# A change to a kernel

A Trainium2 kernel in raw Bass. Each change is traced through the code before it is run; then its result is given, and at the end why.

## The inputs

From the reference program:

~~~python
D_MODEL = 1024
BATCH = 1
SEQ = 256
DEPTH = 1
PLE_DIM = 256
D_FF = 2816
FFN_RES_WEIGHT = 0.5
NORM_EPS = 1e-6
Q_BLOCK = 128
MLA_HEADS = 8
MLA_NOPE = 64
MLA_ROPE = 32
MLA_QK = MLA_NOPE + MLA_ROPE
MLA_V = 64
Q_LORA = 384
KV_LORA = 256
ROPE_BASE = 10000.0
SB_HEADS = 8
SB_HEAD_DIM = 64
SB_WIDTH = SB_HEADS * SB_HEAD_DIM
MLA_WIDTH = MLA_HEADS * MLA_V
COL_CQ = Q_LORA
COL_CKV = KV_LORA
COL_KROPE = MLA_ROPE
COL_SB = 3 * SB_WIDTH
COL_GATES = 2 * D_MODEL
IN_COLS = COL_CQ + COL_CKV + COL_KROPE + COL_SB + COL_GATES
SPLITS = list(np.cumsum([COL_CQ, COL_CKV, COL_KROPE, COL_SB])[:])
DEPTH_2 = 2
N_A_LAYERS = DEPTH_2 // 2
N_B_LAYERS = DEPTH_2 - N_A_LAYERS
N_HEADS = 16
HEAD_DIM = 64
N_KV_GROUPS = 4
HEADS_PER_GROUP = N_HEADS // N_KV_GROUPS
D_FF_2 = 4 * D_MODEL
CONV_WIDTH = 3
CMP_BLOCK = 32
CMP_STRIDE = 16
SEL_BLOCK = 64
SEL_TOP_N = 16
WINDOW = 512
PHI_HIDDEN = 256
N_BUCKETS = 32
MAX_DISTANCE = 128
EPS = 1e-6
NEG_INF = -1e30
FORCED_SCORE = 1e9
def setup_inputs(seed=0):
    out = dict(first_inputs(seed))
    for name, value in second_inputs(seed + 1).items():
        if name != "x":
            out[name + "_2"] = value
    return out
def setup_inputs(seed=0):
    import zlib
    import numpy as np
    out = dict(_drawn_inputs(seed))
    spreads = {}
    factors = {'ffn1_norm': 5.319,
     'mix_norm': 4.787,
     'q_latent_norm': 8.0,
     'kv_latent_norm': 8.0,
     'q_head_norm': 8.0,
     'k_head_norm': 8.0,
     'ffn2_norm': 16.116,
     'ple_norm': 200.0,
     'kv_norm_2': 10.466,
     'cmp_pe_k_2': 200.0,
     'cmp_pe_v_2': 155.781,
     'rel_bias_2': 9.742,
     'norm_mix_2': 3.404,
     'norm_mlp_2': 8.0,
     'p': 5.334,
     'w_ple_gate': 7.445,
     'w_ple_proj': 5.198}
    for name, (base, spread) in spreads.items():
        noise = np.random.default_rng([zlib.crc32(name.encode()), seed]).standard_normal(out[name].shape)
        drawn = base * np.exp(spread * noise) if base else spread * noise
        out[name] = __import__('jax').numpy.asarray(drawn.astype(out[name].dtype))
    for name, factor in factors.items():
        out[name] = (out[name] * factor).astype(out[name].dtype)
    return out
~~~

## The kernel

This version passes the check below. Parts that the changes do not touch are left out, as marked.

~~~python
from contextlib import ExitStack
import numpy as np
import concourse.bass as bass
from concourse import mybir
F32 = mybir.dt.float32
F32R = mybir.dt.float32r
BF16 = mybir.dt.bfloat16
I32 = mybir.dt.int32
ALU = mybir.AluOpType
ACT = mybir.ActivationFunctionType
AX = mybir.AxisListType
P = 128
S = 256
D = 1024
KT = D // P
# ... lines 16 to 19 left out
RING = 3
CH = 2048
HEADS, NOPE, ROPE = 8, 64, 32
QK = NOPE + ROPE
NCMP = S // 16 - 1
NVALID0 = 7
G_HEADS = 16
PAIRS = G_HEADS // 2
# ... lines 28 to 30 left out
UPDATES = 4
# ... lines 32 to 36 left out
C, _at = {}, 0
for _name, _n in _sizes:
    C[_name] = _at
# ... lines 40 to 62 left out
_const = [("ident", 128), ("tri", 128), ("sb_neg", 384), ("mla_neg", 256), ("bucket", 384),
          ("pick", 63), ("pick_two", 63), ("of_keys", 128), ("inv_freq", 1), ("turn", 1), ("shift", 1),
          ("sign", 1), ("has_any", 1)]
CN, _at = {}, 0
for _name, _n in _const:
    CN[_name] = _at
# ... lines 69 to 76 stand in the diff
SECOND, _at = {}, 0
for _name in ("ffn1", "ffn2", "mlp0", "mlp1"):
    SECOND[_name] = _at
    _at += UPS[_name] + KT
ENDS = {"ffn1": 0, "ffn2": KT - 1}
SLOTS = (2, 0, 1)
DOWN_BANKS = (6, 0, 1, 2, 3, 0, 1, 2)
UPD = {"ffn1": 0, "mix": 8, "ffn2": 12, "ple": 20, "mix0": 24, "mlp0": 28, "kv": 36, "mlp1": 40, "final": 48}
# ... lines 85 to 96 left out
        self.eng, self.sem, self.n = eng, sem, 0
# ... lines 98 to 102 left out
    def done(self, ins):
        self.inc(ins)
        self.wait()
def program(nc, x_t, p_t, positions, weights, small, consts, rel_bias, bias_rows, bias_skew, out):
    with ExitStack() as ctx:
        def sb(name, shape, dt=F32):
            return ctx.enter_context(nc.sbuf_tensor(name, shape, dt))
        def sem(name):
            return ctx.enter_context(nc.semaphore(name))
        bank = ctx.enter_context(nc.psum_tensor("bank", [P, 8, 512], F32))
# ... lines 113 to 117 left out
        x_hl = sb("x_hl", [P, KT, 2, S], F32R)
        nsa_t = nc.alloc_sbuf_tensor_at("nsa_t", [P, 2, 2, 768], F32, offset=x_at)
        nsa_p = nc.alloc_sbuf_tensor_at("nsa_p", [P, 2, S], F32, offset=x_at + 2 * 2 * 768 * 4)
        out_g = nc.alloc_sbuf_tensor_at("out_g", [P, KT, S], F32, offset=x_at)
        over = nc.sbuf_base
        gate_or_bias = sb("gate_or_bias", [P, 16, S])
        heads = sb("heads", [P, 16, S])
# ... lines 125 to 130 stand in the diff
        x_h, x_l = x_hl[:, :, 0, :], x_hl[:, :, 1, :]
        y_h, y_l = y_hl[:, :, 0, :], y_hl[:, :, 1, :]
        blk_v = nc.alloc_sbuf_tensor_at("blk_v", [P, 16, 2, 64], F32R, offset=nc.sbuf_base)
# ... lines 134 to 141 left out
        mv = sb("mv", [P, 2, 512])
# ... lines 143 to 152 left out
        hi_split, lo_split, chunk_used = sem("hi_split"), sem("lo_split"), sem("chunk_used")
# ... lines 154 to 158 left out
        setup = sem("setup")
# ... lines 160 to 163 left out
        acc_ready, h_upd, drained = sem("acc_ready"), sem("h_upd"), sem("drained")
# ... lines 165 to 170 left out
        r_head, bc_ready, normed, k_raw, kr_ready, kr_done = (
            sem("r_head"), sem("bc_ready"), sem("normed"), sem("k_raw"), sem("kr_ready"), sem("kr_done"))
        m_scores, m_max, m_exp, m_prob, m_pt, m_ptc, m_pv = (
            sem("m_scores"), sem("m_max"), sem("m_exp"), sem("m_prob"), sem("m_pt"), sem("m_ptc"), sem("m_pv"))
        s_z, s_abs, s_min, s_ln, s_l, s_e, s_x, s_a, s_pv = (
# ... lines 176 to 181 stand in the diff
        gates_done, ple_raw, g_raw = sem("gates_done"), sem("ple_raw"), sem("g_raw")
# ... lines 183 to 185 left out
        q_done, g_sig = sem("q_done"), sem("g_sig")
# ... lines 187 to 197 left out
            return par[:, SM[name] + i:SM[name] + i + n]
# ... lines 199 to 204 stand in the diff
        x_hf, x_lf = x_hlf[:, 0:KT * S], x_hlf[:, KT * S:2 * KT * S]
        by_l = lambda ap: ap.rearrange("p (l n) -> p l n", l=16)
        phi_second, phi_sum = second[0:60, 0, :, :], second[0:60, 1, :, :]
        two = lambda ap: ap.rearrange("p (a b) -> p a b", a=2)
        r_two = r_sb[:, :].rearrange("p (a b) -> p a b", a=1).to_broadcast([P, 2, S])
        m_p = [x_flat[:, 384 * i:384 * i + 384] for i in range(2)]
        m_t = [x_flat[:, 768 + 384 * i:1152 + 384 * i] for i in range(2)]
# ... lines 212 to 218 stand in the diff
        cmp_hid = sv[:, 0, 0:240].rearrange("p (w k n) -> p w k n", w=2, k=2)
# ... lines 220 to 226 left out
        c_t = y_flat[:, 1024:2048]
# ... lines 228 to 231 left out
        z_bank = (1, 3)
        sb_q, sb_k = y_f[:, 0:4, :], y_f[:, 4:8, :]
# ... lines 234 to 239 left out
        def n_parts(k):
            t, e = k // 2, k % 2
            far, own = n_far[t % 3][:, 512 * e:512 * e + 512], n_own[t % 3][:, 256 * e:256 * e + 256]
# ... lines 243 to 254 left out
        def _(sp):
# ... lines 256 to 272 left out
            sp.wait_ge(stored, 16 * UPDATES)
        @block.gpsimd
        def _(pool):
            for n, (t, value) in enumerate(((ones[:, :], 1.0), (zeros[:, :], 0.0), (v_pad[:, :, :], 0.0),
                                            (relb[32:33, :], NEG), (rope_query[0:64, :], 1.0))):
                if n >= 1:
                    pool.wait_ge(setup, n)
                nc.gpsimd.memset(t, value).then_inc(setup, 1)
            pool.wait_ge(setup, 5)
            def low(stage):
                b = HID[stage]
                for j in range(UPS[stage]):
                    pool.wait_ge(hid_hi, b + j + 1)
                    if stage in ("ffn1", "ffn2"):
                        at, src = slice(j, j + 1), hid_f[:, 0:1, :]
                    else:
                        at, src = slice(2 * j, 2 * j + 2), hid_f[:, :, :]
# ... lines 290 to 295 stand in the diff
            pool.dma_start(bass.AP(tensor=bias_skew, offset=0, ap=[[P * SKEW, G_HEADS], [SKEW, P], [1, LINE]]),
                           bass.AP(tensor=bias_rows, offset=0, ap=[[LINE, G_HEADS], [0, P], [1, LINE]])
# ... lines 298 to 303 left out
            low("mlp0")
            pool.wait_ge(chunk_used, C["mlp0"] + 2 * MF)
            toeplitz = bass.AP(tensor=bias_skew, offset=P - 1, ap=[[LINE, P], [P * SKEW, G_HEADS], [1, S]])
            pool.dma_start(gate_or_bias[:, :, :], toeplitz).then_inc(bias_in, 16)
            pool.wait_ge(bias_in, 16)
            pool.wait_ge(op_lo, PC["mix1"] + 1)
# ... lines 310 to 315 stand in the diff
                n_scaled(nc.gpsimd, t, 0).then_inc(n_own_done, 1)
# ... lines 317 to 319 left out
        def _(act):
# ... lines 321 to 348 left out
            def rsqrt(name, rows=slice(0, P), load=True):
# ... lines 350 to 353 left out
                nc.scalar.activation(t_exp[rows, :], t_a[rows, :], ACT.Exp, scale=-0.5).then_inc(r0_ready, 1)
            def operand(name, dst, free=None, chunks=()):
                for j in range(4):
                    if j < len(chunks):
                        nxt(chunks[j])
                    act.wait_ge(h_upd, UPD[name] - UPDATES + j + 1)
# ... lines 360 to 539 left out
            ups("ffn2")
# ... lines 541 to 569 left out
            ups("mlp0")
# ... lines 571 to 619 left out
            def n_copies(t):
# ... lines 621 to 624 left out
                if t % 2 == 0:
                    act.wait_ge(n_pt, 2 * t + 2)
                    nc.scalar.activation(nsa_t[:, t % 2, :, 512:768], two(bank[:, 7, :]), ACT.Copy).then_inc(n_ptx, 1)
            def v_in(w):
                act.wait_ge(chunk_used, C["v_att"] + w + 1)
                for t in range(2):
                    nc.scalar.activation((n_vs, n_vw)[w][:, t, :], bank[:, 6 + w, t * 256:t * 256 + 256], ACT.Copy,
                                         scale=r_tok[:, 0, t:t + 1]).then_inc(v_done, 1)
# ... lines 633 to 635 left out
            v_in(0)
            nxt(C["v_att"])
            for q in range(2):
                c = c_p[:, q, :, :, 0:c_n[q]]
                act.wait_ge(c_sub, q + 1)
# ... lines 641 to 650 stand in the diff
                if t < PAIRS:
                    n_exps(2 * t + 1)
                if t == 2:
                    act.wait_ge(c_pt, 1)
                    nc.scalar.activation(c_t[:, 512:1024], bank[:, 1, :], ACT.Copy).then_inc(c_ptc, 1)
# ... lines 656 to 664 left out
        def _(dve):
# ... lines 666 to 687 left out
            def mean_square(name, ss, width=D):
                dve.wait_ge(ss_ready, NO[name] + 1)
                V.tensor_scalar(t_m[:, :], ss, 1.0 / width, EPS, ALU.mult, ALU.add).then_inc(ms_ready, 1)
# ... lines 691 to 693 left out
            def newton(name, r_out, last=None):
# ... lines 695 to 702 left out
                else:
                    ins.then_inc(last, 1)
# ... lines 705 to 719 left out
                if j == 3:
                    V.tensor_tensor(sq[:, 0, :], sq[:, 0, :], sq[:, 1, :], ALU.add).then_inc(sum_ready, 1)
# ... lines 722 to 736 stand in the diff
                        nxt(c + j)
# ... lines 738 to 740 left out
            def factor(name, bk=SUMS):
                rsqrt(name, bank[:, bk, 0:S], r_out=r_sb[:, :])
# ... lines 743 to 881 left out
            for j in range(3):
                dve.wait_ge(chunk_used, C["latent"] + j + 1)
                b = two(bank[:, TURN + j, :])
                if j < 2:
                    V.tensor_tensor(lat_raw[:, 2 * j:2 * j + 2, :], b, r_two, ALU.mult).then_inc(drained, 1)
                else:
                    V.tensor_tensor(lat_raw[:, 4, :], b[:, 0, :], r_sb[:, :], ALU.mult)
                    V.tensor_tensor(k_rs, b[:, 1, :], r_sb[:, :], ALU.mult).then_inc(drained, 1)
# ... lines 890 to 899 left out
            for j in range(4):
# ... lines 901 to 908 stand in the diff
            nxt(C["sb_v"])
# ... lines 910 to 933 left out
            def keys_in(t):
                b = two(bank[:, 4 + t, :])
                dve.wait_ge(sq_ready, SQ["head"] + t + 6)
                for e in range(2):
                    k = heads[0:NOPE, 8 + 4 * t + e:8 + 4 * t + e + 3:2, :]
                    rows = slice(64 * e, 64 * e + 64)
# ... lines 940 to 942 left out
            def normed_keys(p):
                dve.wait_ge(bc_ready, p // 2 + 1)
                y = heads[:, 8 + 2 * p:10 + 2 * p, :]
                V.tensor_tensor(y, y, two(bank[:, key_bank[p], :]), ALU.mult).then_inc(normed, 1)
# ... lines 947 to 958 left out
            for t in range(2):
                V.tensor_scalar(mv[:, t, :], bank[:, 2 + t, :], r_tok[:, 1, t:t + 1], None, ALU.mult).then_inc(qk_raw, 1)
# ... lines 961 to 1045 left out
            ups("ffn2")
# ... lines 1047 to 1065 left out
            sum_tiles("mix0")
# ... lines 1067 to 1109 left out
            ups("mlp0")
# ... lines 1111 to 1114 left out
            def raw_in(w):
                dve.wait_ge(chunk_used, C["kv_raw"] + w + 1)
                V.tensor_tensor(kv_f[w][:, :, :], two(bank[:, TURN + w, :]), r_two, ALU.mult).then_inc(kv_done, 1)
            def blocks(w, halves):
                dve.wait_ge(kv_done, w + 1)
                pe = col("pe_k" if w == 0 else "pe_v", 0, 16)
                for half in halves:
                    for e in range(2):
                        rows = slice(64 * half, 64 * half + 64)
                        src = kv_f[w][64 * e:64 * e + 64, :, :].rearrange("p a (n l) -> p l a n", l=16)
                        dst = y_flat[rows, 960 * w:960 * w + 960].rearrange("p (l g n) -> p l g n", l=16, g=4)
                        V.tensor_tensor(dst[:, :, e:4:2, :], src[:, :, :, half:half + NCMP],
                                        pe[rows, :].rearrange("p (l a n) -> p l a n", a=1, n=1).to_broadcast(
                                            [64, 16, 2, NCMP]), ALU.add).then_inc(blk_ready, 1)
            def keys_in(w):
                dve.wait_ge(chunk_used, C["k_att"] + w + 1)
                V.tensor_tensor((n_ks, n_kw)[w], two(bank[:, (6, 0)[w], :]), r_two, ALU.mult).then_inc(kv_done, 1)
# ... lines 1132 to 1147 left out
            def query(j):
                dve.wait_ge(chunk_used, NSA_Q[j] + 1)
                V.scalar_tensor_tensor(out=n_q[:, 2 * j:2 * j + 2, :], in0=two(bank[:, NSA_Q_BANK[j], :]),
                                       scalar=0.125, in1=r_two, op0=ALU.mult, op1=ALU.mult).then_inc(q_done, 1)
# ... lines 1152 to 1158 left out
            query(1)
# ... lines 1160 to 1169 stand in the diff
                                ALU.add).then_inc(phi_full, 1)
            def phi_silu(w):
# ... lines 1172 to 1179 stand in the diff
                    dve.wait_ge(half_hi, 1)
                else:
                    dve.wait_ge(hi_split, c + 1)
                a = slice(1024 * half, 1024 * half + 1024)
# ... lines 1184 to 1189 stand in the diff
            phi_silu(1)
# ... lines 1191 to 1213 left out
            def n_copies(t):
# ... lines 1215 to 1218 left out
                if t % 2 == 1:
                    V.tensor_copy(nsa_t[:, t % 2, :, 512:768], two(bank[:, 7, :])).then_inc(n_ptx, 1)
            dve.wait_ge(phi_t, 1)
            V.tensor_copy(sv[:, 0, 0:240], bank[:, 0, 0:240]).then_inc(phi_hid, 1)
            query(3)
# ... lines 1224 to 1226 left out
            for e in range(2):
                rows = slice(64 * e, 64 * e + 64)
# ... lines 1229 to 1237 stand in the diff
            nxt(NSA_Q[3])
# ... lines 1239 to 1245 stand in the diff
                bs = gate_or_bias[:, :, first:256:16].rearrange("p (g t) n -> p t g n", g=4)
# ... lines 1247 to 1258 left out
            for q in range(2):
                g0 = nsa_g[:, q, 0:48:3].rearrange("p (g t) -> p t g", g=4)
# ... lines 1261 to 1264 left out
            def merged(m):
                lo(y_l[:, 2 * m:2 * m + 2, :], two(bank[:, m % 2, :]), y_h[:, 2 * m:2 * m + 2, :])
            for t in range(2, PAIRS + 2):
# ... lines 1268 to 1273 left out
                if t == PAIRS:
                    dve.wait_ge(n_fac, PAIRS)
                    n_scaled(V, PAIRS - 1, 0).then_inc(n_last, 1)
                    n_scaled(V, PAIRS - 1, 1).then_inc(n_last, 1)
# ... lines 1278 to 1281 left out
                if t == 2:
                    dve.wait_ge(c_pt, 1)
                    V.tensor_copy(c_t[:, 0:512], bank[:, 0, :]).then_inc(c_ptc, 1)
# ... lines 1285 to 1295 left out
            for j in range(UPDATES):
                y = out_g[:, 2 * j:2 * j + 2, :]
                V.tensor_tensor(y, y, r_two, ALU.mult).then_inc(y_ready, 1)
        @block.tensor
        def _(pe):
            mm = nc.tensor.matmul
            def product(out_, s, c, m, x, start, stop, **kw):
                mm(out_, w_hi[:, s, c:c + m], x[:, 0, :], start=start, stop=False, **kw)
                mm(out_, w_hi[:, s, c:c + m], x[:, 1, :], start=False, stop=False, **kw)
                return mm(out_, w_lo[:, s, c:c + m], x[:, 0, :], start=False, stop=stop, **kw)
            def wide(out_, s, c, m, x, start, stop):
                kw = dict(skip_group_check=True)
                mm(out_, w_hi[:, s, c:c + m], x, start=start, stop=False, **kw)
                return mm(out_[:, 0:S], w_lo[:, s, c:c + m], x[:, 0, :], start=False, stop=stop, **kw)
            def arrived(count):
                pe.wait_ge(lo_split, count)
            def pair(s, bk, x, pieces=None):
                if pieces is None:
                    for t in range(2):
                        for k in range(KT):
                            last = product(bank[:, bk, t * S:(t + 1) * S], s, k * 256 + t * P, P, x[:, k, :, :],
                                           k == 0, k == KT - 1)
                    return last
                n = NP[pieces]
                for p in range(n):
                    pe.wait_ge(op_lo, PC[pieces] + p + 1)
                    for t in range(2):
                        for k in range(KT // n * p, KT // n * (p + 1)):
# ... lines 1324 to 1329 stand in the diff
                    for j in range(2):
                        if a == 0:
                            arrived(c + j + 1)
                        for p in range(a, b):
                            if j == 0:
# ... lines 1335 to 1343 stand in the diff
                                between()
            def up(s, slot, x, pieces=None, first=False):
                if pieces is None:
                    for t in range(2):
                        for k in range(KT):
                            last = wide(bank[:, 2 * slot + t, :], s, k * 256 + t * P, P, x[:, k, :, :], k == 0,
# ... lines 1350 to 1352 left out
                for p in range(n):
# ... lines 1354 to 1359 left out
                    for t in range(2):
                        for k in range(KT // n * p, KT // n * (p + 1)):
                            last = wide(bank[:, 2 * slot + t, :], s, k * 256 + t * P, P, x[:, k, :, :], k == 0,
                                        k == KT - 1)
                return last
            def up_halves(slot, x):
                for half in range(2):
# ... lines 1367 to 1370 left out
                    for t in range(2):
                        for k in range(KT // 2 * half, KT // 2 * (half + 1)):
# ... lines 1373 to 1380 stand in the diff
                        o = bk(t)
                        a, b = x[:, k, 0, tok], x[:, k, 1, tok]
                        wh, wl = w_hi[:, s, c:c + width], w_lo[:, s, c:c + width]
                        kw = dict(skip_group_check=True)
                        mm(o, a, wh, start=first and n == 0, stop=False, **kw)
                        mm(o, a, wl, start=False, stop=False, **kw)
                        ins = mm(o, b, wh, start=False, stop=last_ and n == len(kts) - 1, **kw)
                return ins
            def sum_squares(count, bk=SUMS, tile=0):
                pe.wait_ge(sum_ready, count)
                mm(bank[:, bk, 0:S], ones[:, :], sq[:, tile, :], start=True, stop=True).then_inc(ss_ready, 1)
# ... lines 1392 to 1398 left out
            def feed_forward(stage, x, norm_no):
                c0, b, nf = C[stage], HID[stage], TILES[stage]
                upd = {"ffn1": UPD["mix"], "ffn2": UPD["ple"], "mlp0": UPD["kv"], "mlp1": UPD["final"]}[stage] - KT
                for j in range(UPS[stage]):
                    first = c0 + j == 0
# ... lines 1404 to 1409 left out
                    else:
                        up((c0 + j) % RING, SLOTS[j % 3], x, stage if j == 0 else None, first).then_inc(chunk_used, 1)
                    if j == (1 if stage == "ffn1" else 0):
                        sum_squares(norm_no)
                for i in range(KT * nf):
# ... lines 1415 to 1420 left out
                    if f == 0 and o >= 5:
                        pe.wait_ge(h_upd, upd + o - 3)
# ... lines 1423 to 1430 left out
            def project(name, banks, x, piece, waits=None):
# ... lines 1432 to 1477 left out
            last.then_inc(k_raw, 1)
            kw = dict(skip_group_check=True)
            for hd in range(8):
                if hd % 2 == 0:
                    pe.wait_ge(sq_ready, SQ["head"] + hd // 2 + 2)
                rows = slice(32 * (hd % 2), 32 * (hd % 2) + 32)
                mm(bank[rows, SUMS, 0:S], cst("pick", 32, 31 - hd // 2), sq[:, hd, :], start=hd < 2, stop=hd >= 6, **kw)
            pe.wait_ge(sq_ready, SQ["head"] + 7)
            for o in range(4):
                rows = slice(64 + 32 * (o % 2), 96 + 32 * (o % 2))
                mm(bank[rows, SUMS, 0:S], cst("pick_two", 32, 31 - 2 * (o // 2)), x_f[:, o, :], start=o < 2, stop=o >= 2, **kw)
            mm(bank[:, SUMS, S:2 * S], con[64:96, CN["of_keys"]:CN["of_keys"] + P], x_f[64:96, 4, :], start=True,
               stop=True, **kw).then_inc(ss_ready, 1)
# ... lines 1491 to 1493 left out
            def gate_steps(a, b):
                for n in range(a, b):
# ... lines 1496 to 1498 left out
                    if t == 0 and k == 0:
# ... lines 1500 to 1502 left out
                        if j >= 2:
                            pe.wait_ge(drained, DRAIN["gates"] + j - 1)
                    last = product(bank[:, 6 + j % 2, t * S:(t + 1) * S], c % RING, k * 256 + t * P, P, x_hl[:, k, :, :], k == 0, k == KT - 1)
                    if t == 1 and k == KT - 1:
                        last.then_inc(chunk_used, 1)
# ... lines 1508 to 1523 left out
            pe.wait_ge(rq_done, 2)
# ... lines 1525 to 1544 stand in the diff
                    gate_steps(16, 32)
                if hd >= 1:
                    g = hd - 1
                    r = slice(64 * (g % 2), 64 * (g % 2) + 64)
# ... lines 1549 to 1551 left out
                    mm(e[:, 128:256], ones[:, :], s_lm[:, 256:384], start=False, stop=True, **kw).then_inc(s_e, 1)
# ... lines 1553 to 1560 left out
                    cols = slice(g * 64, g * 64 + 64)
# ... lines 1562 to 1570 left out
                    mm(om[:, 128:256], mv[:, 1, cols], mt[:, 256:384], start=False, stop=True, **kw).then_inc(m_pv, 2)
                    mm(os[:, 128:256], sv[:, 1, cols], sp_[:, 256:384], start=False, stop=True, **kw).then_inc(s_pv, 1)
            gate_steps(124, 128)
            for half in range(2):
                for w in range(2):
# ... lines 1576 to 1578 left out
                    for o in range(4):
                        dst = bank[:, 4 * half + 2 * w + o // 2, (o % 2) * S:(o % 2) * S + S]
                        for k in range(4):
# ... lines 1582 to 1591 stand in the diff
            sum_squares(6, 3)
            arrived(C["ple_proj"] + 1)
            for o in range(KT):
                for k in range(2):
                    last = product(bank[:, 4 + o // 2, (o % 2) * S:(o % 2) * S + S], C["ple_proj"] % RING,
                                   k * D + o * P, P, x_hl[:, k, :, :], k == 0, k == 1)
            last.then_inc(chunk_used, 1)
            for j in range(1, 4):
                arrived(PLE_GATE[j] + 1)
                if j == 3:
# ... lines 1602 to 1608 stand in the diff
                for j in range(3):
                    arrived(i * 3 + (c + j + 1))
# ... lines 1611 to 1620 stand in the diff
            c = C["kv_raw"] + 1
            arrived(c + 1)
            pair(c % RING, TURN + 1, x_hl).then_inc(chunk_used, 1)
            project("k_att", [6, 0], x_hl, None)
            transposed_factors(2, r_sb)
            T = nc.tensor.transpose
            kw = dict(skip_group_check=True)
            def query(j):
                c = NSA_Q[j]
                arrived(c + 1)
                pair(c % RING, NSA_Q_BANK[j], y_hl, "mix1" if j == 0 else None).then_inc(chunk_used, 1)
            def n_score(t):
                if t >= 1:
                    pe.wait_ge(n_max, 2 * t)
                j = t // 4
                def piece(e, o, tok, keys):
                    r = slice(64 * e, 64 * e + 64)
                    return mm(o, n_q[r, t, tok], heads[r, keys[0], keys[1]], start=True, stop=True, **kw)
                q0, q1 = slice(0, 128), slice(128, 256)
                sel, win = (8 + j, slice(0, 256)), (10 + j, slice(0, 256))
                near = (slice(8 + j, 12, 2), slice(0, 128))
                piece(0, bank[:, 4, 0:256], q0, near).then_inc(n_near, 1)
                piece(1, bank[:, 3, 0:256], q1, sel)
                piece(0, bank[:, 2, 0:256], q1, sel)
                piece(1, bank[:, 3, 256:512], q1, win)
                piece(0, bank[:, 2, 256:512], q1, win).then_inc(n_scores, 1)
                pe.wait_ge(n_near, t + 1)
                piece(1, bank[:, 4, 256:512], q0, near).then_inc(n_scores, 1)
# ... lines 1649 to 1666 left out
            def n_out(t):
# ... lines 1668 to 1670 left out
                if t >= 4 and t % 2 == 0:
                    pe.wait_ge(op_lo, PC["o_nsa"] + t // 2 - 1)
# ... lines 1673 to 1679 stand in the diff
                            mm(o, n_vs[:, 0, cols], nt[:, 0:256], start=True, stop=False, **kw)
# ... lines 1681 to 1687 stand in the diff
                            ins = mm(o[:, 128:256], n_vw[:, 1, cols], nt[:, 640:768], start=False, stop=True, **kw)
                ins.then_inc(n_pv, 1)
            query(0)
            c = C["nsa_gate"]
            arrived(c + 1)
            for k in range(KT):
                both = w_hi[:, c % RING, P * k:P * k + P]
                mm(bank[:, 2, 0:S], both, y_h[:, k, :], start=k == 0, stop=False)
                last = mm(bank[:, 2, 0:S], both, y_l[:, k, :], start=False, stop=k == KT - 1)
            last.then_inc(chunk_used, 1)
# ... lines 1698 to 1704 left out
            def compress(w):
                pe.wait_ge(op_lo, PC["blk_k"] + w + 1)
                for half in range(2):
                    c = PHI[2 * w + half]
                    arrived(c + 1)
                    for l in range(8):
# ... lines 1711 to 1714 left out
                        last = mm(o, both, wl, start=False, stop=half == 1 and l == 7)
                    last.then_inc(chunk_used, 1)
            pe.wait_ge(setup, 7)
# ... lines 1718 to 1720 left out
            pe.wait_ge(g_sig, 1)
# ... lines 1722 to 1731 left out
            for g in range(4):
                e = g % 2
                for k in range(2):
                    at = 256 + (g // 2) * 16
                    mm(bank[64 * e:64 * e + 64, 0, at:at + NCMP],
                       col("phi_k2", k * 64, 64), cmp_hid[:, 0, k, g * NCMP:(g + 1) * NCMP],
                       start=k == 0, stop=k == 1, **kw)
            for g in range(4):
                for k in range(2):
# ... lines 1741 to 1753 stand in the diff
                at = (t % 4) * 128 + (t // 4) * 64
                for q in range(2):
                    o = bank[:, q, at:at + 64].rearrange("p (e n) -> p e n", e=2)[:, :, 0:c_n[q]]
# ... lines 1757 to 1763 stand in the diff
                    arrived(c + 1)
# ... lines 1765 to 1776 stand in the diff
                    out_piece(0, 0)
                if t == 2:
                    pe.wait_ge(v_done, 4)
                if t - 2 < PAIRS:
# ... lines 1781 to 1799 left out
                out_piece(j, 3)
# ... lines 1801 to 1807 stand in the diff
            for n in range(4):
# ... lines 1809 to 1814 left out
    def put(name, a, row=0):
# ... lines 1816 to 1852 left out
    def rows(a, kt=None):
# ... lines 1854 to 1967 left out
~~~

## The check

Each version is built for the chip and then run in the instruction-level simulator with its race detector on. The run must end, and the outputs must be finite and agree with the reference within bounds. A version can fail by a data race, a semaphore race, a deadlock, NaN or inf, wrong values, a read of memory that it has not written, or a refusal by the build. The simulator fills memory that was never written with NaN and refuses most reads of bytes that still belong to an earlier tile.

## Change 1, to the kernel above

~~~diff
--- before.py
+++ after.py
@@ -69,8 +69,8 @@
     _at += _n
 N_CONST = _at
 ACC, TURN, SUMS = 0, 4, 7
-OUT_BANKS = (0, 1, 2, 3)
-NSA_OUT_BANKS = (4, 3, 2, 0)
+OUT_BANKS = ((0, 1), (2, 1), (6, 1), (0, 0))
+NSA_OUT_BANKS = ((3, 1), (6, 1), (0, 1), (2, 0))
 HID = {"ffn1": 0, "ffn2": FF, "mlp0": 2 * FF, "mlp1": 2 * FF + MF}
 UPS = {"ffn1": FF, "ffn2": FF, "mlp0": MF, "mlp1": MF}
 TILES = {"ffn1": FF, "ffn2": FF, "mlp0": 2 * MF, "mlp1": 2 * MF}
@@ -125,6 +125,8 @@
         f_at = nc.sbuf_base
         x_f, y_f = sb("x_f", [P, KT, S]), sb("y_f", [P, KT, S])
         blk_k = nc.alloc_sbuf_tensor_at("blk_k", [P, 16, 2, 64], F32R, offset=f_at)
+        sb_odd = [nc.alloc_sbuf_tensor_at(f"sb_odd{i}", [P, 2, S], F32, offset=nc.sbuf_base + (5 + 2 * i) * 2 * S * 4)
+                  for i in range(2)]
         y_hl = sb("y_hl", [P, KT, 2, S], F32R)
         hidden = nc.alloc_sbuf_tensor_at("hidden", [P, 2 * MF, 2, S], F32R, offset=over)
         second = sb("second", [P, 2, 2, S])
@@ -176,6 +178,7 @@
             sem("s_z"), sem("s_abs"), sem("s_min"), sem("s_ln"), sem("s_l"), sem("s_e"), sem("s_x"), sem("s_a"),
             sem("s_pv"))
         merged_done = sem("merged_done")
+        masks = sem("masks")
         ple_sig = sem("ple_sig")
         bias_ready, bias_out, bias_in = sem("bias_ready"), sem("bias_out"), sem("bias_in")
         bias_mm = sem("bias_mm")
@@ -199,6 +202,7 @@
         def cst(name, n, i=0):
             return con[:, CN[name] + i:CN[name] + i + n]
         ident = cst("ident", P)
+        halves = lambda b, a: bank[:, b[0]:b[0] + b[1] + 1:b[1], a * S:a * S + S]
         flat = lambda t: t[:, :, :].rearrange("p a b -> p (a b)")
         x_flat, sq_flat, y_flat = flat(x_f), flat(sq), flat(y_f)
         x_hlf = x_hl[:, :, :, :].rearrange("p a b c -> p (a b c)")
@@ -212,7 +216,7 @@
         s_t1 = x_flat[:, 1536:1920]
         s_t2, s_m, s_lm = (sq_flat[:, 384 * i:384 * i + 384] for i in range(3))
         s_p = [sq_flat[:, 1152 + 384 * i:1536 + 384 * i] for i in range(2)]
-        v_cmp = mv[:, 0, 0:64]
+        v_cmp = mv[:, 0, 0:256]
         c_stat = mv[:, 1, 160:288].rearrange("p (a q h) -> p a q h", a=4, q=2)
         k_cmp = mv[:, 1, 0:64].rearrange("p (j e n) -> p j e n", j=2, e=2)
         nsa_g = mv[:, 1, 64:160].rearrange("p (a b) -> p a b", a=2)
@@ -290,6 +294,10 @@
                     nc.gpsimd.tensor_tensor(hidden[:, at, 1, :], src, hidden[:, at, 0, :].bitcast(F32),
                                             ALU.subtract).then_inc(hid_lo, 1)
             low("ffn1")
+            pool.wait_ge(chunk_used, C["latent"])
+            nc.gpsimd.memset(sb_q[64:128, :, :], 0.0).then_inc(masks, 1)
+            for t in sb_odd:
+                nc.gpsimd.memset(t[0:64, :, :], 0.0).then_inc(masks, 1)
             pool.wait_ge(bias_ready, 1)
             pool.dma_start(bias_rows.ap(), bias_1d[:, :]).then_inc(bias_out, 16)
             pool.wait_ge(bias_out, 16)
@@ -310,6 +318,7 @@
             nc.gpsimd.memset(blk_k[:, :, :, 60:64].bitcast(F32), 0.0).then_inc(setup, 1)
             nc.gpsimd.memset(blk_v[:, :, :, 60:64].bitcast(F32), 0.0).then_inc(setup, 1)
             pool.wait_ge(op_lo, PC["blk_v"] + 1)
+            nc.gpsimd.memset(v_cmp, 0.0).then_inc(setup, 1)
             nc.gpsimd.memset(y_flat[:, 0:1024], 0.0).then_inc(setup, 1)
             for t in range(PAIRS - 1):
                 pool.wait_ge(n_fac, t + 1)
@@ -641,10 +650,11 @@
                 nc.scalar.activation(c, c, ACT.Exp).then_inc(c_exp, 1)
             n_exps(2)
             n_exps(3)
-            v_in(1)
             for t in range(2, PAIRS + 2):
                 if t < PAIRS:
                     n_exps(2 * t)
+                if t == 2:
+                    v_in(1)
                 n_copies(t - 2)
                 if t == PAIRS:
                     nxt(C["v_att"] + 1)
@@ -722,15 +732,18 @@
             def sum_tiles(name):
                 for j in range(1, 4):
                     sum_step(name, j)
-            def update_piece(scale, j, bk):
+            def update_piece(j, banks):
                 hj = h[:, 2 * j:2 * j + 2, :]
-                V.scalar_tensor_tensor(out=hj, in0=two(bank[:, bk, :]), scalar=scale, in1=hj, op0=ALU.mult,
-                                       op1=ALU.add).then_inc(h_upd, 1)
+                if banks[1] == 0:
+                    V.tensor_tensor(hj, hj, two(bank[:, banks[0], :]), ALU.add).then_inc(h_upd, 1)
+                    return
+                st.done(V.tensor_tensor(hj, hj, halves(banks, 0), ALU.add))
+                V.tensor_tensor(hj, hj, halves(banks, 1), ALU.add).then_inc(h_upd, 1)
             def project_out(stage, following, d_h, d_l, banks=OUT_BANKS):
                 c = C[stage]
                 for j in range(4):
                     dve.wait_ge(chunk_used, c + j + 1)
-                    update_piece(1.0, j, banks[j])
+                    update_piece(j, banks[j])
                     if j >= 1:
                         operand_piece(following, d_h, d_l, j - 1)
                     if j < 3:
@@ -901,8 +914,14 @@
                 c = C["sb_q"] + j
                 dve.wait_ge(chunk_used, c + 1)
                 b = two(bank[:, TURN + (DRAIN["sb"] + j) % 3, :])
-                V.scalar_tensor_tensor(out=y_f[:, 2 * j:2 * j + 2, :], in0=b, scalar=0.125 if j < 2 else 1.0,
-                                       in1=r_two, op0=ALU.mult, op1=ALU.mult).then_inc(drained, 1)
+                if j < 2:
+                    dve.wait_ge(masks, 3)
+                    for rows, q in ((slice(0, 64), sb_q[0:64, 2 * j:2 * j + 2, :]), (slice(64, 128), sb_odd[j][64:128, :, :])):
+                        ins = V.scalar_tensor_tensor(out=q, in0=b[rows], scalar=0.125, in1=r_two[rows], op0=ALU.mult,
+                                                     op1=ALU.mult)
+                else:
+                    ins = V.tensor_tensor(y_f[:, 2 * j:2 * j + 2, :], b, r_two, ALU.mult)
+                ins.then_inc(drained, 1)
                 nxt(c)
             rsqrt("c_q", bank[:, SUMS, 0:S], width=384, r_out=r_lat[:, 0, :])
             rsqrt("c_kv", bank[:, 3, 0:S], width=256, r_out=r_lat[:, 1, :], last=r_ready)
@@ -1160,10 +1179,6 @@
             lo(blk_v[:, :, 1, 0:60], by_l(y_flat[:, 960:1920]), blk_v[:, :, 0, 0:60])
             nxt(PHI[0])
             nxt(PHI[1])
-            dve.wait_ge(g_sig, 1)
-            g0 = nsa_g[:, 0, 0:48:3]
-            st.done(V.tensor_scalar(g0, g0, cst("has_any", 1), None, ALU.mult))
-            V.memset(mv[:, 1, 0:64], 0.0)
             def phi_add(w):
                 dve.wait_ge(phi_low, w + 1)
                 V.tensor_tensor(phi_sum[:, w, :], bank[0:60, PHI_BANK[w], 0:256], phi_second[:, w, :],
@@ -1172,8 +1187,6 @@
                 dve.wait_ge(phi_full, w + 1)
                 dve.wait_ge(phi_sig, w + 1)
                 V.tensor_tensor(phi_h[:, w, :], phi_sum[:, w, :], t_exp[0:60, :], ALU.mult).then_inc(phi_hid, 1)
-            phi_add(0)
-            query(2)
             c = NSA_Q[2] + RING
             for half in range(2):
                 if half == 0:
@@ -1184,6 +1197,12 @@
                 ins = V.tensor_tensor(w_lo[:, c % RING, a], raw[:, c % RING, a], w_hi[:, c % RING, a].bitcast(F32),
                                       ALU.subtract)
             ins.then_inc(lo_split, 1)
+            phi_add(0)
+            query(2)
+            dve.wait_ge(g_sig, 1)
+            g0 = nsa_g[:, 0, 0:48:3]
+            st.done(V.tensor_scalar(g0, g0, cst("has_any", 1), None, ALU.mult))
+            V.memset(mv[:, 1, 0:64], 0.0)
             phi_silu(0)
             nxt(PHI[2])
             phi_add(1)
@@ -1229,9 +1248,10 @@
                 src = bank[rows, 0, 256:288].rearrange("p (a b) -> p a b", a=2)
                 ins = V.tensor_copy(k_cmp[rows, :, e, 0:NCMP], src[:, :, 0:NCMP])
             ins.then_inc(cmp_done, 1)
+            dve.wait_ge(setup, 8)
             for g in range(4):
                 rows = slice(32 * g, 32 * g + NCMP)
-                ins = V.tensor_copy(v_cmp[rows, :], bank[rows, 0, 320:384])
+                ins = V.tensor_copy(v_cmp[rows, 64 * g:64 * g + 64], bank[rows, 0, 320:384])
             ins.then_inc(cmp_done, 1)
             nxt(PHI[3])
             n_factors(0)
@@ -1239,7 +1259,7 @@
             c_max, c_sum, c_rec, c_fac = (c_stat[:, m, :, :] for m in range(4))
             by_head = lambda ap: ap.rearrange("p (t g) -> p t g", t=4)
             dve.wait_ge(c_scores, 1)
-            dve.wait_ge(setup, 8)
+            dve.wait_ge(setup, 9)
             for q in range(2):
                 c = c_p[:, q, :, :, 0:c_n[q]]
                 first = (159, 31)[q]
@@ -1324,6 +1344,16 @@
                             last = product(bank[:, bk, t * S:(t + 1) * S], s, k * 256 + t * P, P, x[:, k, :, :],
                                            k == 0 and t == 0, k == KT - 1, skip_group_check=True)
                 return last
+            def out_tile(banks, s, t, k, x, start, stop):
+                if banks[1] == 0:
+                    return product(bank[:, banks[0], t * S:(t + 1) * S], s, k * 256 + t * P, P, x[:, k, :, :],
+                                   start and t == 0, stop, skip_group_check=True)
+                return wide(bank[:, banks[0] + t * banks[1], :], s, k * 256 + t * P, P, x[:, k, :, :], start, stop)
+            def out_chunk(banks, s, x):
+                for t in range(2):
+                    for k in range(KT):
+                        last = out_tile(banks, s, t, k, x, k == 0, k == KT - 1)
+                last.then_inc(chunk_used, 1)
             def two_pairs(c, banks, x, pieces, cut, between=None):
                 n = NP[pieces]
                 for a, b in ((0, cut), (cut, n)):
@@ -1335,9 +1365,7 @@
                                 pe.wait_ge(op_lo, PC[pieces] + p + 1)
                             for t in range(2):
                                 for k in range(KT // n * p, KT // n * (p + 1)):
-                                    last = product(bank[:, banks[j], t * S:(t + 1) * S], (c + j) % RING,
-                                                   k * 256 + t * P, P, x[:, k, :, :], k == 0 and t == 0, k == KT - 1,
-                                                   skip_group_check=True)
+                                    last = out_tile(banks[j], (c + j) % RING, t, k, x, k == 0, k == KT - 1)
                         if b == n:
                             last.then_inc(chunk_used, 1)
                             if j == 0 and between is not None:
@@ -1373,8 +1401,8 @@
                             last = wide(bank[:, 2 * slot + t, :], 1, k * 256 + t * P, P, x[:, k, :, :], k == 0,
                                         k == KT - 1)
                 return last
-            def tokens(s, bk, width, kts, x, base, first, last_):
-                for t in range(2):
+            def tokens(s, bk, width, kts, x, base, first, last_, tiles=(0, 1)):
+                for t in tiles:
                     for n, k in enumerate(kts):
                         tok = slice(t * P, t * P + P)
                         c = base + n * width if isinstance(base, int) else base[n]
@@ -1525,20 +1553,20 @@
             pe.wait_ge(normed, 1)
             for hd in range(HEADS + 1):
                 if hd < HEADS:
+                    if hd == 1:
+                        pe.wait_ge(normed, 4)
+                    if hd >= 2:
+                        pe.wait_ge(s_x, hd - 1)
+                    z = bank[:, z_bank[hd % 2], :]
+                    k = sb_k[:, hd // 2, :]
+                    q = sb_q[:, hd // 2, :] if hd % 2 == 0 else sb_odd[hd // 4][:, hd // 2 % 2, :]
+                    mm(z[:, 0:256], k[:, 0:128], q, start=True, stop=False, **kw)
+                    mm(z[:, 256:384], k[:, 128:256], q[:, 128:256], start=False, stop=False, **kw).then_inc(s_z, 1)
                     if hd >= 1:
                         pe.wait_ge(m_max, hd)
-                    if hd == 1:
-                        pe.wait_ge(normed, 4)
                     q, k = heads[:, hd, :], heads[:, 8 + hd, :]
                     mm(bank[:, 0, 0:128], q[:, 0:128], k[:, 0:128], start=True, stop=True)
                     mm(bank[:, 0, 128:384], q[:, 128:256], k, start=True, stop=True).then_inc(m_scores, 1)
-                    if hd >= 2:
-                        pe.wait_ge(s_x, hd - 1)
-                    z = bank[:, z_bank[hd % 2], :]
-                    r = slice(64 * (hd % 2), 64 * (hd % 2) + 64)
-                    q, k = sb_q[r, hd // 2, :], sb_k[r, hd // 2, :]
-                    mm(z[:, 0:256], k[:, 0:128], q, start=True, stop=False, **kw)
-                    mm(z[:, 256:384], k[:, 128:256], q[:, 128:256], start=False, stop=False, **kw).then_inc(s_z, 1)
                 if hd == 0:
                     pe.wait_ge(qk_raw, 10)
                     key_factors(2)
@@ -1582,10 +1610,12 @@
                             last = product(dst, c % RING, k * 512 + o * P, P, y_hl[:, 4 * w + k, :, :], k == 0, k == 3)
                     last.then_inc(chunk_used, 1)
             c = C["w_out"]
-            two_pairs(c, (0, 1), x_hl, "merged", 2)
+            two_pairs(c, OUT_BANKS, x_hl, "merged", 2)
             for j in range(2, 4):
                 arrived(c + j + 1)
-                pair((c + j) % RING, j, x_hl).then_inc(chunk_used, 1)
+                if j == 3:
+                    pe.wait_ge(h_upd, UPD["ffn2"] - UPDATES + 1)
+                out_chunk(OUT_BANKS[j], (c + j) % RING, x_hl)
             feed_forward("ffn2", y_hl, 5)
             pe.wait_ge(h_upd, UPD["ple"] - KT + 6)
             project("ple_gate0", [0], y_hl, "ple")
@@ -1602,7 +1632,7 @@
                     pe.wait_ge(ms_ready, NO["ple"] + 1)
                 pair(PLE_GATE[j] % RING, j, y_hl).then_inc(chunk_used, 1)
             c = C["conv_in"]
-            two_pairs(c, (TURN, TURN + 1), x_hl, "mix0", 3, between=lambda: sum_squares(7))
+            two_pairs(c, ((TURN, 0), (TURN + 1, 0)), x_hl, "mix0", 3, between=lambda: sum_squares(7))
             arrived(c + 3)
             pair((c + 2) % RING, TURN + 2, x_hl).then_inc(chunk_used, 1)
             with pe.Fori(1, 4) as i:
@@ -1611,10 +1641,12 @@
                     pe.wait_ge(drained, i * 3 + (DRAIN["conv"] + j - 2))
                     pair((c + j) % RING, TURN + j, x_hl).then_inc(chunk_used, 1)
             c = C["conv_out"]
-            two_pairs(c, (0, 1), y_hl, "conv", 3)
+            two_pairs(c, OUT_BANKS, y_hl, "conv", 3)
             for j in range(2, 4):
                 arrived(c + j + 1)
-                pair((c + j) % RING, j, y_hl).then_inc(chunk_used, 1)
+                if j == 3:
+                    pe.wait_ge(h_upd, UPD["mlp0"] - UPDATES + 1)
+                out_chunk(OUT_BANKS[j], (c + j) % RING, y_hl)
             feed_forward("mlp0", x_hl, 8)
             project("kv_raw", [TURN], x_hl, "kv")
             sum_squares(9)
@@ -1673,7 +1705,7 @@
                 for part in range(5):
                     for e in range(2):
                         grp = 2 * (t // 4) + e
-                        cols, own = slice(64 * grp, 64 * grp + 64), slice(32 * grp, 32 * grp + NCMP)
+                        cols = slice(64 * grp, 64 * grp + 64)
                         nt = nsa_t[:, t % 2, e, :]
                         o = bank[64 * e:64 * e + 64, t // 2 % 2, (t % 2) * S:(t % 2) * S + S]
                         if part == 0:
@@ -1681,7 +1713,7 @@
                         elif part == 1:
                             mm(o, n_vw[:, 0, cols], nt[:, 256:512], start=False, stop=False, **kw)
                         elif part == 2:
-                            mm(o, v_cmp[own, :], c_t[own, (t % 4) * S:(t % 4) * S + S], start=False, stop=False, **kw)
+                            mm(o, v_cmp[:, cols], c_t[:, (t % 4) * S:(t % 4) * S + S], start=False, stop=False, **kw)
                         elif part == 3:
                             mm(o[:, 128:256], n_vs[:, 1, cols], nt[:, 512:640], start=False, stop=False, **kw)
                         else:
@@ -1741,13 +1773,13 @@
                     ins = mm(bank[32 * g:32 * g + NCMP, 0, 320:384], cmp_hid[:, 1, k, g * NCMP:(g + 1) * NCMP],
                              col("phi_v2", k * 64, 64), start=k == 0, stop=k == 1, **kw)
             ins.then_inc(phi_mm, 1)
-            def value(w):
+            def value(w, tiles=(0, 1)):
                 c = C["v_att"] + w
                 arrived(c + 1)
-                tokens(c % RING, lambda t: bank[:, 6 + w, t * 256:t * 256 + 256], 256, range(KT), x_hl, 0, True,
-                       True).then_inc(chunk_used, 1)
+                return tokens(c % RING, lambda t: bank[:, 6 + w, t * 256:t * 256 + 256], 256, range(KT), x_hl, 0, True,
+                              True, tiles)
             pe.wait_ge(q_done, 3)
-            value(0)
+            value(0).then_inc(chunk_used, 1)
             pe.wait_ge(q_done, 4)
             pe.wait_ge(cmp_done, 2)
             for t in range(KT):
@@ -1757,7 +1789,9 @@
                     ins = mm(o, n_q[:, t, P * q:P * q + P], k_cmp[:, t // 4, :, 0:c_n[q]], start=True, stop=True)
             ins.then_inc(c_scores, 1)
             n_score(1)
-            value(1)
+            value(1, (0,))
+            n_score(2)
+            value(1, (1,)).then_inc(chunk_used, 1)
             def out_piece(j, p):
                 c, n = C["nsa_out"] + j, NP["o_nsa"]
                 if p == 0:
@@ -1765,12 +1799,11 @@
                 pe.wait_ge(op_lo, PC["o_nsa"] + p + 1)
                 for t in range(2):
                     for k in range(KT // n * p, KT // n * (p + 1)):
-                        last = product(bank[:, NSA_OUT_BANKS[j], t * S:(t + 1) * S], c % RING, k * 256 + t * P, P,
-                                       y_hl[:, k, :, :], k == 0 and t == 0, k == KT - 1, skip_group_check=True)
+                        last = out_tile(NSA_OUT_BANKS[j], c % RING, t, k, y_hl, k == 0, k == KT - 1)
                 if p == n - 1:
                     last.then_inc(chunk_used, 1)
             for t in range(2, PAIRS + 3):
-                if t < PAIRS:
+                if 2 < t < PAIRS:
                     n_score(t)
                 if t == PAIRS:
                     pe.wait_ge(n_max, 2 * PAIRS)
@@ -1801,7 +1834,7 @@
             for j in range(2, 4):
                 c = C["nsa_out"] + j
                 arrived(c + 1)
-                pair(c % RING, NSA_OUT_BANKS[j], y_hl).then_inc(chunk_used, 1)
+                out_chunk(NSA_OUT_BANKS[j], c % RING, y_hl)
             feed_forward("mlp1", x_hl, 10)
             pe.wait_ge(sum_ready, 11)
             mm(bank[:, SUMS, 0:S], ones[:, :], sq[:, 0, :], start=True, stop=False)
~~~

### Trace

1. Hunks in order.
- `OUT_BANKS` and `NSA_OUT_BANKS` become (bank, step) pairs.
- `sb_odd` is two [128,2,256] F32 views inside `y_hl`; `masks` is a new semaphore; `halves` reads one half of each of two banks.
- `v_cmp` grows from 64 to 256 columns of `mv[:, 0]`.
- Pool: three memsets with `masks`; a `v_cmp` memset takes `setup` 8, moving the `y_flat` memset to 9.
- ACT: `v_in(1)` moves behind `n_exps(4)`.
- DVE: `update_piece` in two adds; `sb_q` written as two half-partition pieces; `phi_add(0)`, `query(2)`, gate scaling and the `k_cmp` memset move behind the split of chunk `NSA_Q[2] + RING`; `v_cmp` is written block-diagonally after `setup` 8.
- PE: `out_tile`/`out_chunk`, `tokens(..., tiles)`, z matmuls before MLA scores, `h_upd` waits before output chunk 3, K=128 for `v_cmp`, `value(1)` split around `n_score(2)`.

2. Arithmetic of `wide`. The first matmul has moving operand [128,2,256], so 512 columns: hi·hi in 0:256 and hi·lo in 256:512. The second adds lo·hi to 0:256. For tile t the bank is `banks[0] + t * banks[1]`. For (6,1), `halves` slices 6:8:1, banks 6 and 7, at columns 0 or 256. Both halves are added to `hj`, with `st.done` between the dependent DVE adds. Each `tensor_tensor` has one PSUM input, which is legal. `h_upd` still rises once per piece.

3. Accumulation flags. In the wide form start is `k == 0` for each tile, and each tile owns a bank. The Trainium skill's PSUM page says the first matmul clears the bits of its whole bank in the written quadrants; the other open groups sit in other banks. In the (0,0) form start is only at t=0, k=0; tile 1 finds its bits clear and overwrites. `(TURN, 0)` keeps the old form for conv_in.

4. Reuse of bank 0 by chunk 3. `UPD["ffn2"] - UPDATES + 1` = 12 - 4 + 1 = 9, the first update after the 8 of ffn1, so banks 0,1 have been read. For conv, 28 - 4 + 1 = 25, likewise the first after 24. DVE reaches update 0 from `chunk_used` of chunk 0 alone, so no cycle arises. The increment sits on the second add, so both halves are finished.

5. Chunk 2 uses bank 7, which is `SUMS`. Does the next `sum_squares` overwrite it? It waits for `sum_ready`, raised at j == 3, after `update_piece(2)` on the same DVE stream and after that engine's reads. Bank 6 in conv was a TURN bank; chunk 2 follows all conv operand pieces, which consume those drains.

6. w_out chunk 0 now starts bank 1 after merged piece 0 alone; before, bank 1 waited for two pieces. Is bank 1 still being read? The projection loop puts w=0 into banks 4·half+0,1 and w=1 into 4·half+2,3. Banks 0,1 thus hold the w=0 products, finished one chunk before w=1. If DVE drains w=0 before w=1, both are read before piece 0 exists; if it drains per piece, bank 1 would be raced. Those DVE lines are left out. Chunk 1 in banks 2,3 comes after pieces 0 and 1, which cover both. This stays an open risk rather than a finding.

7. NSA output. Chunk 0 in banks 3,4 waits `n_max` 16, the release that `n_score` itself uses for banks 2 to 4. Chunk 1 in banks 6,7 must follow the last transposes' copies; its first issue is in left-out lines. Chunks 2 (0,1) and 3 (2) follow every operand piece, hence the `merged` reads and the last scores. The next stage's up slot 2 is banks 4,5, and its first operand piece needs update 0, which reads bank 4.

8. `sb_odd` offsets are (5 + 2i)·2048 bytes, exactly `y_hl` tiles 5 and 7. The second projection reads tiles 4..7 as the SB output, so tile 5 belongs to heads 2,3 and tile 7 to heads 6,7. `sb_odd[0]` serves heads 1,3 and `sb_odd[1]` heads 5,7. Output for tile 5 needs the PV of head 3, issued later than z(3); tile 7 needs head 7. Tile 6, written after head 5, is untouched by the views. The latents need five tiles, 0..4 if packed from the start; that line is unseen.

9. Zero halves. `sb_q[64:128]` and `sb_odd[0:64]` are zeroed by Pool after `chunk_used >= C["latent"]`, after PE has finished ffn1. DVE waits `masks` 3 before writing the complementary partitions, and `normed` follows on DVE before PE reads. Every one of 128 rows is written. Head 7 reads `sb_odd[1][:, 1]`, tile 3, matching `sb_k[:, 3]`; the other head meets zeros.

10. Attention order. z(hd) now waits `s_x >= hd-1` ahead of m_scores(hd). For hd=2 it needs head 0's s_x, whose s_e was issued in PE trip 1. A cycle needs DVE or ACT to consume m_scores(2) before s_x(0); those loops are left out, and PE's own trip order gives no such need. `normed` 4 now precedes z(1), and m_scores(1) still follows it.

11. `v_cmp`. Pool writes zeros over all 128 rows and 256 columns; DVE waits `setup` 8, overlays rows 32g..32g+14 at columns 64g, then raises `cmp_done`. `c_t` is copied from whole banks, and `c_p` padding is zero by the `y_flat` memset, now awaited as 9. Cross-group products are finite times zero. PE's `setup` 7 keeps its meaning. Printed aliases of `mv` use row 1; any in left-out lines cannot be checked.

12. Moved DVE split. Slot c % RING equals the slot of `NSA_Q[2]`, still read by PE's query(2), while DVE's own `chunk_used` wait now comes later. The split waits `half_hi` or `hi_split`; ACT rewrites `w_hi` of that same slot, so it too has to await PE's use. ACT's wait is unseen. A deadlock would come if ACT wanted `phi_full` anywhere ahead of the second of those halves, also unseen.

13. The k_cmp memset still precedes the k_cmp copies, and `g_sig` still precedes the scaling.

14. `value(1)`: tile 0 completes, n_score(2) uses banks 2..4, and tile 1's start clears only bits in bank 7, not data. `chunk_used` rises after tile 1. ACT's n_exps(4) needs n_score(2), now issued ahead of tile 1; v_in(1) then supplies `v_done` 4. No printed cycle remains.

15. Weighing: no printed line proves a fault. The riskiest accesses are bank 1 after merged piece 0, supported by the w-major bank layout but not closed by a printed line, and the two order changes of steps 10 and 12. The riskiest new aliases, `sb_odd`, are supported by tile numbering and `dve.wait_ge(masks, 3)`. A pass is the forecast, with a race as the main alternative.

Verdict before the run: it passes the check (chance of passing: 69 in 100).

### Result

The version failed with a data race.

~~~text
RaceCondition: Single-core race (core 0)
READ(x_hl) without proper synchronization with prior op WRITE(nsa_p_50) which is DVE instruction #949, but this READ is only synchronized with DVE instructions through #935.
Prior Instruction I-4089 : DVE TENSOR_TENSOR_REDUCE_ADD_MIN out=[dt.float32@nsa_p_50_set+128:[[512, 128], [1, 128]], dt.float32@stat_set+73:[[96, 128], [1, 1]]] in=[dt.float32@bank_set+2176:[[4096, 128], [1, 128]], dt.float32@gate_or_bias_set+640:[[4096, 128], [1, 128]], 300000000000000000000000000000000000000, -1] isa_opcode=174 verify=True op_name=TENSOR_TENSOR_REDUCE_ADD_MIN rd1_en=True subdim=0 shape=CustomDveShape.TTSS imm2=0.0 row=2 perf_max=0 stateful=False 
Current Instruction I-10799 :  PE Matmult out=[dt.float32@bank_set+3840:[[4096, 128], [1, 256]]] in=[dt.float32r@w_hl_set+9728:[[12288, 128], [1, 256]], dt.float32r@x_hl_set+3200:[[4096, 128], [1, 128]]] start_tensor_calc=False stop_tensor_calc=False tile_size=(128, 128) tile_position=(0, 0) 
~~~

## Trying a fix

The message pairs a DVE write of `nsa_p` (instruction #949) with a later PE read of `x_hl`. The write takes bank 4, column 128, with bias offset 640 = head 2: the near scores of pair 2. The read starts at 3200 = 6·512 + 128, the hi part of tile 6, tokens 128:256; it targets 3840, bank 7, column 256, so it is `value(1, (1,))`. `nsa_p` starts at `x_at` + 3072 floats and covers all of tile 6, hi and lo. The change issues `n_score(2)` before that call, so `n_scores` releases DVE while x is still needed. A wait in PE would come too late, since the overwrite destroys x. Both token tiles are therefore put ahead of `n_score(2)`. Pair 1 was scored before `value(1)` already in the passing version.

~~~diff
--- before.py
+++ after.py
@@ -1790,7 +1790,6 @@
             ins.then_inc(c_scores, 1)
             n_score(1)
-            value(1, (0,))
+            value(1).then_inc(chunk_used, 1)
             n_score(2)
-            value(1, (1,)).then_inc(chunk_used, 1)
             def out_piece(j, p):
                 c, n = C["nsa_out"] + j, NP["o_nsa"]
~~~

With both tiles of `value(1)` issued first, the `n_scores` increments of pair 2 follow every read of tile 6, and DVE and ACT wait on those scores. No semaphore count changes. `n_score(2)` waits for `n_max` 4 from pair 1 and for PE's own `n_near` 3, while `v_in(1)` still follows `n_exps(4)`, so no printed cycle appears. The remaining risk is a later fault that this one hid, chiefly chunk 1 of `nsa_out` in banks 6 and 7. Chance of passing: 84 in 100.

The patched version passed the check.

The run confirms that the race goes once both tiles of `value(1)` precede `n_score(2)`; the patched version was not run on a chip. This is a cure. It gives up scoring pair 2 between the two token tiles, and leaves `tiles` always at its default. "`n_scores` releases DVE" and "DVE and ACT wait on those scores" guess at left-out waits: the near product of e=0 raises `n_near`, and `n_scores` rises after later products.

## Why change 1 failed

The rule that decides the case is one of lifetime: `nsa_p` lies two lines below `x_hl` at `x_at + 2 * 2 * 768 * 4`, and may be filled only after the last read of the x tile under it.

Before the change, all of `value(1)` stood ahead of `n_score(2)`, which was the loop's first call. Matmuls complete in program order by the Trainium skill's TensorE page, so any increment of pair 2's scores came after those reads. A chip could be harmed by the changed order: engines are unsynchronized, and scores could replace `x_hl` in the window values (not run).

The trace in hindsight. Step 14 stopped short of the deciding check. It said of `value(1)` and `n_score(2)` that "tile 0 completes, n_score(2) uses banks 2..4, and tile 1's start clears only bits in bank 7", checking PSUM and deadlock but not the SBUF operand `x_hl`.

The `nsa_p` allocation is printed, and `n_parts` picks `n_own[t % 3]` with 512 floats per set, exactly the size of `nsa_p`. A third set first met at pair 2 was therefore visible as a question, though the list itself is left out.

Step 15 weighed bank 1, the orders of steps 10 and 12 and the new `sb_odd` aliases, and forecast a pass; both its ranking of the risks and the forecast were wrong. The older `nsa_p` alias, exposed by the new order, was not on its list. The counts in step 4 and the offsets in step 8 recount correctly.

To carry over. When an instruction that signals another engine is moved ahead of reads, list the buffers that its consumers write and check their aliases against every operand still to be read, in SBUF as well as PSUM.
